# A change to a kernel

A Trainium2 kernel in raw Bass. Each change is traced through the code before it is run; then its result is given, and at the end why.

## The inputs

From the reference program:

~~~python
D_MODEL = 1024
BATCH = 1
SEQ = 1024
DEPTH = 1
DEC_BATCH = 8
DEC_SEQ = 8
PAST_LEN = 8192
PAGE_SIZE = 128
HEAD_DIM = 64
N_RET_HEADS = 8
N_ATT_HEADS = 8
RET_WIDTH = N_RET_HEADS * HEAD_DIM
ATT_WIDTH = N_ATT_HEADS * HEAD_DIM
MIX_WIDTH = RET_WIDTH + ATT_WIDTH
W_IN_COLS = 4 * RET_WIDTH + 3 * ATT_WIDTH
RET_CHUNK = 128
DIL_PATTERNS = ((128, 1), (512, 4), (2048, 16))
MAX_WINDOW = 2048
ATT_BLOCK = 128
N_BUCKETS = 32
MAX_DISTANCE = 2048
ROPE_BASE = 10000.0
D_FF = -(-8 * D_MODEL // (3 * 256)) * 256
NORM_EPS = 1e-6
GN_EPS = 1e-5
kernel_name = 'hymba_retention_dilated_swa_decoder_step'
_drawn_inputs = setup_inputs
def setup_inputs(seed: int = 0) -> dict:
    key = jax.random.key(seed)
    ks = jax.random.split(key, 20)
    f32 = jnp.float32
    L = min(MAX_WINDOW, PAST_LEN)
    nrm = lambda k, shape, s: jax.random.normal(k, shape, f32) * s
    gain = lambda k, shape: 1.0 + 0.05 * jax.random.normal(k, shape, f32)
    return {
        'x_prompt': nrm(ks[0], (BATCH, SEQ, D_MODEL), 1.0),
        'x_sample': nrm(ks[1], (DEC_BATCH, DEC_SEQ, D_MODEL), 1.0),
        'state_ret': nrm(ks[2], (DEPTH, DEC_BATCH, N_RET_HEADS, HEAD_DIM, HEAD_DIM), 1.0),
        'cache_k_win': nrm(ks[3], (DEPTH, DEC_BATCH, L, N_ATT_HEADS, HEAD_DIM), 1.0),
        'cache_v_win': nrm(ks[4], (DEPTH, DEC_BATCH, L, N_ATT_HEADS, HEAD_DIM), 1.0),
        'rel_bias': nrm(ks[5], (N_BUCKETS, N_ATT_HEADS), 0.5),
        'w_in': nrm(ks[6], (DEPTH, D_MODEL, W_IN_COLS), D_MODEL ** -0.5),
        'g_ret': gain(ks[7], (DEPTH, N_RET_HEADS, HEAD_DIM)),
        'w_out': nrm(ks[8], (DEPTH, MIX_WIDTH, D_MODEL), MIX_WIDTH ** -0.5),
        'g_pre_mix': gain(ks[9], (DEPTH, D_MODEL)),
        'g_post_mix': gain(ks[10], (DEPTH, D_MODEL)),
        'g_pre_ffn': gain(ks[11], (DEPTH, D_MODEL)),
        'g_post_ffn': gain(ks[12], (DEPTH, D_MODEL)),
        'w_gu': nrm(ks[13], (DEPTH, D_MODEL, 2 * D_FF), D_MODEL ** -0.5),
        'w_down': nrm(ks[14], (DEPTH, D_FF, D_MODEL), D_FF ** -0.5),
    }
def setup_inputs(seed=0):
    import zlib
    import numpy as np
    out = dict(_drawn_inputs(seed))
    spreads = {}
    factors = {}
    for name, (base, spread) in spreads.items():
        noise = np.random.default_rng([zlib.crc32(name.encode()), seed]).standard_normal(out[name].shape)
        drawn = base * np.exp(spread * noise) if base else spread * noise
        out[name] = __import__('jax').numpy.asarray(drawn.astype(out[name].dtype))
    for name, factor in factors.items():
        out[name] = (out[name] * factor).astype(out[name].dtype)
    return out
~~~

## The kernel

This version passes the check below. Parts that the changes do not touch are left out, as marked.

~~~python
import numpy as np
from contextlib import ExitStack
import concourse.bass as bass
from concourse import mybir
F32 = mybir.dt.float32
F32R = mybir.dt.float32r
ALU = mybir.AluOpType
ACT = mybir.ActivationFunctionType
AXX = mybir.AxisListType.X
D_MODEL, SEQ, DEC_B, DEC_T, PAST = 1024, 1024, 8, 8, 8192
HD, NH, NPAIR = 64, 8, 4
WID = NH * HD
# ... lines 13 to 17 left out
KT = D_MODEL // 128
PT = SEQ // 128
TT = PT + 1
# ... lines 21 to 36 left out
    rows = np.zeros((N_BUCKETS + 1,) + d.shape, np.float32)
    b = t5_bucket(np.maximum(d, 0))
    for n in range(N_BUCKETS):
        rows[n] = (b == n) & (c > 0)
    rows[N_BUCKETS] = np.where(c > 0, np.log(np.maximum(c, 1)), NEG)
# ... lines 42 to 76 left out
    rows = [16 * p + j for j in range(WIDE)]
    rows += [REST + 16 * (p // 4) + 8 + 2 * (p % 4) + j for j in range(2)]
    rows += [np.where(p < DEC_T, L + p, 10 * L)]
    rows = np.stack(rows)
# ... lines 81 to 99 left out
def known(t, value):
    return isinstance(t, int) and t == value
# ... lines 102 to 107 left out
        sb = lambda n, s: ctx.enter_context(nc.sbuf_tensor(n, s, F32))
        self.A = A
# ... lines 110 to 113 left out
        self.qk_landed, self.vg_landed = ([nc.alloc_semaphore(f"{n}_landed{i}") for i in range(2)] for n in ("qk", "vg"))
# ... lines 115 to 120 left out
    def load_qk(self, eng, z, t, par, rows=128):
        eng.dma_start(self.zr[0:rows, par, 0:2].rearrange("p a h d -> p (a h d)"),
                      z[bass.ds(t * 128, rows), 0:2 * WID]).then_inc(self.qk_landed[par], 16)
    def load_vg(self, eng, z, t, par, rows=128):
        eng.dma_start(self.zr[0:rows, par, 2:4].rearrange("p a h d -> p (a h d)"),
                      z[bass.ds(t * 128, rows), 2 * WID:4 * WID]).then_inc(self.vg_landed[par], 16)
def in_projection(nc, A, z, h_hi, h_lo, ident, kept, tab, ret):
    GROUPS = ZC // WID
    HK = KT // 2
# ... lines 130 to 133 left out
        sb = lambda n, s, d=F32: ctx.enter_context(nc.sbuf_tensor(n, s, d))
        ps = lambda n, s: ctx.enter_context(nc.psum_tensor(n, s, F32))
        sem = lambda n: nc.alloc_semaphore("p1_" + n)
        w_raw = sb("w_raw", [128, 2, HK, WID])
# ... lines 138 to 151 left out
        w_landed = [sem(f"w_landed{i}") for i in range(2)]
# ... lines 153 to 247 left out
                def evacuate(c, t):
                    n = tile_rows(t)
                    act.wait_ge(z_done, TT * c + t + 1)
                    if not isinstance(c, int) or c > 0 or t >= 3:
                        act.wait_ge(z_stored[t % 3], 48 * c + 16 * (t // 3))
                    act.copy(z_out[128 - n:128, t % 3, :], z_ps[t % 3][128 - n:128, :]).then_inc(z_evac, 1)
# ... lines 254 to 282 left out
                def normalise(t):
                    n = tile_rows(t)
                    dve.wait_ge(squared, t + 1)
                    dve.tensor_scalar(stat[0:n, 1, t:t + 1], stat[0:n, 0, t:t + 1], 1.0 / D_MODEL, EPS,
                                      ALU.mult, ALU.add).then_inc(mean_ready, 1)
                    dve.wait_ge(rstd_ready, t + 1)
                    dve.tensor_scalar(xn[0:n, t % 2, :], xt[0:n, t % 2, :], stat[0:n, 2, t:t + 1], None,
                                      ALU.mult).then_inc(xn_ready, 1)
# ... lines 291 to 368 left out
def by(t):
    return t + 2
def diagonal(t4, par):
    return t4[HD * par:HD * par + HD, :, HD * par:HD * par + HD]
class DistanceTables:
    K, KEYS = N_BUCKETS + 1, STILES * 128
    rows = staticmethod(lambda g: 66 if g == 2 else 99)
    def __init__(self, nc, ctx, A, tab, bias_p, bias_s):
        sb = lambda n, s, d=F32: ctx.enter_context(nc.sbuf_tensor(n, s, d))
        sem = lambda n: nc.alloc_semaphore("p0_" + n)
        self.A, self.tab, self.bias_p, self.bias_s = A, tab, bias_p, bias_s
# ... lines 380 to 383 left out
        self.ps = ctx.enter_context(nc.psum_tensor("table_ps", [128, 512], F32))
# ... lines 385 to 387 left out
    def load(self, sp):
        sp.wait_ge(self.ones_set, 1)
        for n in range(3):
            sp.dma_start(self.rel[n * self.K:n * self.K + N_BUCKETS, :], self.A["rel_bias"]).then_inc(self.landed, 16)
        sp.dma_start(self.whose[:, :], self.A["c_whose"]).then_inc(self.landed, 16)
# ... lines 393 to 431 left out
        sb = lambda n, s, d=F32: ctx.enter_context(nc.sbuf_tensor(n, s, d))
        ps = lambda n, s: ctx.enter_context(nc.psum_tensor(n, s, F32))
        sem = lambda n: nc.alloc_semaphore("p2_" + n)
# ... lines 435 to 438 left out
        qT = sb("qT2", [128, NPAIR, 128])
        kT = sb("kT2", [128, 2, NPAIR, 128])
# ... lines 441 to 443 left out
        S = sb("S", [128, 2, NPAIR, 128])
# ... lines 445 to 456 left out
        qk_landed, vg_landed, rope_landed, tab_landed = ret.qk_landed, ret.vg_landed, ret.rope_landed, ret.tab_landed
# ... lines 458 to 487 left out
                def store(t, par, rows=128):
                    sp.wait_ge(mix_ready, by(t))
                    sp.dma_start(mix[bass.ds(t * 128, rows), 0:WID], mixr[0:rows, par, :]).then_inc(mix_stored[par], 16)
# ... lines 491 to 495 left out
                def step(t, par):
                    if not known(t, PT - 1):
                        sp.wait_ge(qk_ready, by(t))
                        ret.load_qk(sp, z, t + 2, par, NS if known(t, SAMPLE - 2) else 128)
                    if not known(t, 0):
                        store(t - 1, 1 - par)
                        ret.load_vg(sp, z, t + 1, 1 - par, NS if known(t, SAMPLE - 1) else 128)
# ... lines 503 to 560 left out
                def step(t, par, i=0):
                    decayed_keys(t, 128, kdec)
                    cosine(t + 1, 1 - par, next_lap(t, i))
                    decayed_state(t, par)
                    if not known(t, 0):
                        gain(t - 1)
                        late(t - 1)
# ... lines 568 to 597 left out
                def step(t, par, i=0):
                    evacuate(t, 128)
                    if not known(t, 0):
                        square(t - 1)
                    swish_gate(t, par, lap(t, par, i))
# ... lines 603 to 776 left out
                    mm.then_inc(update_done, 1)
def load_pair(eng, z, q_n, k_n, qk_landed, p):
# ... lines 779 to 952 stand in the diff
    eng.dma_start(K[:, par, WIDE:WIDE + 2, :].rearrange("p j c -> p (j c)"), rest(rows)).then_inc(landed[par], 16)
    eng.dma_start(K[0:DEC_T, par, STILES - 1, :], z[bass.ds(SEQ + b * DEC_T, DEC_T), 5 * WID:6 * WID]).then_inc(landed[par], 16)
def load_values(eng, A, z, V, landed, b, g):
    rows = window(A["cache_v_win"], b)
    if g < 2:
        eng.dma_start(V[:, 4 * g:4 * g + 4, :].rearrange("p j c -> p (j c)"), wide(rows, 4 * g, 4)).then_inc(landed[g], 16)
    else:
        eng.dma_start(V[:, WIDE:WIDE + 2, :].rearrange("p j c -> p (j c)"), rest(rows)).then_inc(landed[g], 16)
        eng.dma_start(V[0:DEC_T, STILES - 1, :], z[bass.ds(SEQ + b * DEC_T, DEC_T), 6 * WID:7 * WID]).then_inc(landed[g], 16)
# ... lines 962 to 967 left out
def sample_attention(nc, A, z, mix, bias_s, ident, K, V, K_landed, V_landed, ahead):
    RING, C, GROUPS = 4, NH * DEC_T, 3
    KEYS = STILES * 128
# ... lines 971 to 981 left out
    with ExitStack() as ctx:
        sb = lambda n, s, d=F32: ctx.enter_context(nc.sbuf_tensor(n, s, d))
        ps = lambda n, s: ctx.enter_context(nc.psum_tensor(n, s, F32))
        sem = lambda n: nc.alloc_semaphore("p4_" + n)
        K_hi, K_lo = (sb(n, [128, NPAIR, STILES, 128], F32R) for n in ("K_hi", "K_lo"))
        V_hi, V_lo = (sb(n, [128, STILES, WID], F32R) for n in ("V_hi", "V_lo"))
        q_n, q_b = sb("q_n4", [NS, WID]), sb("q_b", [128, 2, NPAIR, DEC_T])
# ... lines 989 to 991 left out
        E, P_T = sb("E4", [128, KEYS]), sb("P_T4", [128, STILES, 2, C], F32R)
        mins, least = sb("mins", [128, GROUPS]), sb("least4", [128, 1])
        total, share = sb("total4", [128, 1]), sb("share4", [128, 1])
        own, sum_t = sb("own", [128, WID]), sb("sum_t", [128, 128])
        O, out = sb("O4", [128, WID]), sb("out4", [DEC_T, WID])
        T_ps = [ps(f"T4_ps{i}", [128, 4, 128]) for i in range(RING)]
        S_ps = [ps(f"S4_ps{i}", [128, 512]) for i in range(GROUPS)]
        O_ps = ps("O_ps4", [128, WID])
# ... lines 1000 to 1011 left out
        with nc.Block() as block:
# ... lines 1013 to 1022 left out
                def store(b):
                    sp.wait_ge(out_ready, by(b))
                    sp.dma_start(mix[bass.ds(SEQ + b * DEC_T, DEC_T), WID:2 * WID], out[:, :]).then_inc(stored, 16)
# ... lines 1026 to 1089 left out
                def exp(b):
                    act.wait_ge(least_ready, b + 1)
                    act.wait_ge(share_ready, by(b - 1))
                    act.activation(E[:, :], E[:, :], ACT.Exp, bias=least[:, 0:1], scale=-1.0,
                                   accum_out=total[:, 0:1]).then_inc(P_ready, 1)
# ... lines 1095 to 1104 left out
                def evacuate(b):
                    act.wait_ge(sum_done, by(b))
                    act.wait_ge(stored, 16 * b + 16)
                    act.copy(out[:, :], O_ps[0:DEC_T, :]).then_inc(out_ready, 1)
# ... lines 1109 to 1198 left out
            def _(pe):
                pe.sem_inc(V_done, GROUPS)
                pe.sem_inc(sum_done, 1)
                def free(b, i):
                    if not known(b, 0) or i >= RING:
                        pe.wait_ge(lo_ready, entry(b, i) - RING + 1)
# ... lines 1205 to 1273 left out
                for p in range(NPAIR):
                    mm = pe.transpose(O_ps[:, NS * p:NS * p + NS], q_n[:, 128 * p:128 * p + 128], ident[0:NS, 0:NS])
                mm.then_inc(q_turned, 1)
                pe.wait_ge(q_ready, 2)
# ... lines 1278 to 1284 stand in the diff
        ps = lambda n, s: ctx.enter_context(nc.psum_tensor(n, s, F32))
# ... lines 1286 to 1291 stand in the diff
        g_post, g_rows, gT = sb("g_post", [128, D_MODEL]), sb("g_rows5", [KT, 128]), sb("gT5", [128, KT])
        stat, mhalf = sb("stat5", [128, 6]), sb("mhalf5", [128, 1])
        m_ps = [ps(f"m5_ps{i}", [128, HK, 128]) for i in range(2)]
        x_ps = [ps(f"x5_ps{i}", [128, HK, 128]) for i in range(2)]
        y_ps = [ps(f"y5_ps{i}", [128, D_MODEL]) for i in range(2)]
        m_landed, x_landed, xm_stored = ([sem(f"{n}{i}") for i in range(2)] for n in ("m_landed", "x_landed", "xm_stored"))
# ... lines 1298 to 1300 left out
        (m_turned, m_hi_ready, m_lo_ready, y_done, y_squared, y_mean, y_rstd, y_ready, xm_ready, xm_squared, xm_mean,
         xm_rstd, xn_ready, x_turned, hg_ready, hi_ready, lo_ready) = map(
            sem, ("m_turned", "m_hi_ready", "m_lo_ready", "y_done", "y_squared", "y_mean", "y_rstd", "y_ready", "xm_ready",
                  "xm_squared", "xm_mean", "xm_rstd", "xn_ready", "x_turned", "hg_ready", "hi_ready", "lo_ready"))
# ... lines 1305 to 1324 stand in the diff
                    sp.wait_ge(xm_ready, by(t))
                    sp.dma_start(x_mid[bass.ds(t * 128, rows), :], xm[0:rows, par, :]).then_inc(xm_stored[par], 16)
                x_p = A["x_prompt"][0]
                sp.dma_start(g_rows[:, :], A["g_pre_ffn"][0].rearrange("(k p) -> k p", p=128)).then_inc(g_landed, 16)
                load(0, 0, x_p[0:128, :])
                for k in range(HK, KT):
                    sp.wait_ge(w_lo_ready, k - HK + 1)
# ... lines 1332 to 1341 stand in the diff
                store(S, 0, NS)
                sp.wait_ge(xm_stored[0], 80)
                sp.wait_ge(xm_stored[1], 64)
            @block.gpsimd
            def _(pool):
# ... lines 1347 to 1351 left out
                def residual(t, par, i=0):
# ... lines 1353 to 1362 left out
                def low(t, n=128):
                    for q in range(2):
                        pool.wait_ge(hi_ready, half(t, q))
# ... lines 1366 to 1379 stand in the diff
                for s in (m_hi_ready, y_squared, xm_squared):
                    act.sem_inc(s, 1)
                act.sem_inc(hi_ready, 2)
                def mix_high(t, par):
                    act.wait_ge(m_turned, by(t))
# ... lines 1385 to 1391 stand in the diff
                    act.wait_ge(xm_ready, by(t - 1))
                    act.activation(y[:, :], y_ps[par][:, :], ACT.Square, accum_out=stat[:, 0:1]).then_inc(y_squared, 1)
# ... lines 1394 to 1397 left out
                def high(t, n=128):
                    for q in range(2):
                        act.wait_ge(hg_ready, half(t, q))
                        act.copy(h_hi[:, HK * q:HK * q + HK, bass.ds(t * 128, n)], hg[:, q, :, 0:n]).then_inc(hi_ready, 1)
                def step(t, par, i=0):
                    if not known(t, S):
                        mix_high(t + 1, 1 - par)
                    square_y(t, par)
                    if not known(t, 0):
                        high(t - 1)
                    square_x(t, par)
# ... lines 1409 to 1416 left out
            def _(dve):
                for s in (m_lo_ready, y_mean, y_ready, xm_mean, xn_ready):
                    dve.sem_inc(s, 1)
                dve.sem_inc(hg_ready, 2)
                def mix_low(t, par):
# ... lines 1422 to 1428 stand in the diff
                    dve.tensor_scalar(stat[:, 1:2], stat[:, 0:1], 1.0 / D_MODEL, EPS, ALU.mult, ALU.add).then_inc(y_mean, 1)
                    dve.wait_ge(y_rstd, by(t))
                    dve.scalar_tensor_tensor(y[:, :], y_ps[par][:, :], stat[:, 2:3], g_post[:, :], ALU.mult, ALU.mult).then_inc(y_ready, 1)
# ... lines 1432 to 1442 left out
                def step(t, par, i=0):
                    if not known(t, S):
                        mix_low(t + 1, 1 - par)
                    scale_y(t, par)
                    if not known(t, 0):
                        gain(t - 1)
                    scale_x(t, par)
# ... lines 1450 to 1461 left out
            def _(pe):
                for s in (m_turned, y_done):
                    pe.sem_inc(s, 1)
                pe.sem_inc(x_turned, 2)
# ... lines 1466 to 1472 stand in the diff
                    pe.wait_ge(m_lo_ready, by(t))
                    pe.wait_ge(y_ready, by(t - 2)) if (not isinstance(t, int) or t >= 2) else None
# ... lines 1475 to 1482 left out
                def turn_x(t):
                    pe.wait_ge(xn_ready, by(t))
                    for q in range(2):
                        pe.wait_ge(hg_ready, half(t - 1, q))
                        for k in range(HK):
                            c = (HK * q + k) * 128
                            mm = pe.transpose(x_ps[q][:, k, :], xn[:, c:c + 128], ident[:, :])
# ... lines 1490 to 1504 stand in the diff
    HK, SUB, GROUP_D = KT // 2, 2, 2 * TT
    GROUPS = D_FF // (128 * SUB)
    CHUNKS = ((0, 364), (364, 362), (726, 362))
    UNITS = SUB * len(CHUNKS)
# ... lines 1509 to 1511 left out
    rows = lambda t: slice(128 - tile_rows(t), 128)
    whole = lambda t: 4 + GROUP_D * (GROUPS - 1) + 2 * t + 2
    with ExitStack() as ctx:
        sb = lambda n, s, d=F32: ctx.enter_context(nc.sbuf_tensor(n, s, d))
        ps = lambda n, s: ctx.enter_context(nc.psum_tensor(n, s, F32))
        sem = lambda n: nc.alloc_semaphore("p6_" + n)
# ... lines 1518 to 1698 left out
                def scale(t):
                    dve.wait_ge(rstd_ready, t + 1)
                    dve.scalar_tensor_tensor(acc[rows(t), t, :], acc[rows(t), t, :], stat[rows(t), 2, t:t + 1],
                                             g_post[rows(t), :], ALU.mult, ALU.mult).then_inc(scaled, 1)
# ... lines 1703 to 1771 left out
OUTPUTS = {
    "y_prompt": (1, SEQ, D_MODEL), "y_sample": (DEC_B, DEC_T, D_MODEL),
    "state_p": (1, 1, NH, HD, HD), "k_prompt": (1, 1, SEQ, NH, HD), "v_prompt": (1, 1, SEQ, NH, HD),
    "state_s": (1, DEC_B, NH, HD, HD), "ks_sample": (1, DEC_B, L, NH, HD), "vs_sample": (1, DEC_B, L, NH, HD),
}
# ... lines 1777 to 1786 stand in the diff
                in_projection(nc, A, z, h_hi, h_lo, ident, kept, tab, ret)
        sems = lambda name, n: [nc.alloc_semaphore(f"{name}{i}") for i in range(n)]
        qk_landed, padded = nc.alloc_semaphore("qk_landed"), nc.alloc_semaphore("padded")
        K_landed, V_landed, w_landed = sems("K_landed", 2), sems("V_landed", 3), sems("w_landed", KT // 2)
        with_2_3, with_2_4, with_3_4, with_4_5 = ExitStack(), ExitStack(), ExitStack(), ExitStack()
        hold = lambda life, side, name, shape, dtype=F32: life.enter_context(nc.sbuf_tensor(name, shape, dtype, side=side))
        bias_s = hold(with_2_4, "right", "bias_s", [128, STILES * 128])
        bias_p = hold(with_2_3, "left", "bias_p", [128, NH, SEQ])
        q_n, k_n = (hold(with_2_3, "left", n, [128, PT, 128]) for n in ("q_n", "k_n"))
        retention(nc, A, z, mix, ident, ret, A["state_p"][0, 0], A["state_s"][0], tab, bias_p, bias_s,
                  lambda sp: load_pair(sp, z, q_n, k_n, qk_landed, 0))
        K, V = hold(with_3_4, "right", "K", [128, 2, STILES, WID]), hold(with_3_4, "right", "V", [128, STILES, WID])
        def clear_padding(pool):
            for pad in (K[:, 0, STILES - 1, :], K[:, 1, STILES - 1, :], V[:, STILES - 1, :]):
                pool.memset(pad, 0.0).then_inc(padded, 1)
        def load_first_window(sp):
            sp.wait_ge(padded, 3)
# ... lines 1804 to 1810 stand in the diff
        load_w_out = lambda sp: [load_out_piece(sp, A, w_raw, w_landed, k) for k in range(KT // 2)]
        sample_attention(nc, A, z, mix, bias_s, ident, K, V, K_landed, V_landed, load_w_out)
        with_3_4.close()
# ... lines 1814 to 1820 stand in the diff
    import concourse.bacc as bacc
# ... lines 1822 to 1825 left out
    A = {n: nc.dram_tensor(n, a.shape, mybir.dt.from_np(a.dtype), kind="ExternalInput").ap() for n, a in arrays.items()}
    for n, shape in OUTPUTS.items():
        A[n] = nc.dram_tensor(n, shape, F32, kind="ExternalOutput").ap()
# ... lines 1829 to 1831 left out
~~~

## The check

Each version is built for the chip and then run in the instruction-level simulator with its race detector on. The run must end, and the outputs must be finite and agree with the reference within bounds. A version can fail by a data race, a semaphore race, a deadlock, NaN or inf, wrong values, a read of memory that it has not written, or a refusal by the build. The simulator fills memory that was never written with NaN and refuses most reads of bytes that still belong to an earlier tile.

## Change 1, to the kernel above

~~~diff
--- before.py
+++ after.py
@@ -779,174 +779,246 @@
     rows = z[0:SEQ, :].rearrange("(t p) c -> p t c", p=128)
     for n, dst in enumerate((q_n, k_n)):
         eng.dma_start(dst[:, :, :], rows[:, :, bass.ds((4 + n) * WID + p * 128, 128)]).then_inc(qk_landed, 16)
-def prompt_attention(nc, A, z, mix, bias, ident, q_n, k_n, qk_landed, clear, ahead):
-    UNITS = 2 * PT
-    at = lambda p, u: UNITS * p + u + 3
+class Region:
+    def __init__(self, nc, lo, hi):
+        self.nc, self.next, self.hi = nc, lo, hi
+    def __call__(self, name, shape, dtype=F32):
+        here = self.next
+        self.next += 4 * int(np.prod(shape[1:]))
+        assert self.next <= self.hi, name
+        return self.nc.alloc_sbuf_tensor_at(name, shape, dtype, offset=here)
+def prompt_attention(nc, A, z, mix_t, bias, ident, q_n, k_n, qk_landed, clear, ahead, spare):
+    UNITS, LAST = NPAIR * PT, NPAIR * PT - 1
+    RING, PER_PAIR = 3, 28
+    pair, tile = (lambda g: g // PT), (lambda g: g % PT)
+    parts = lambda g: 1 if tile(g) < 4 else 2
+    def turn_at(g, r, i):
+        p, t = pair(g), tile(g)
+        n = 4 + PER_PAIR * p + (2 * t if t < 4 else 8 + 4 * (t - 4)) + r * parts(g) + i
+        return n + 4 if t == PT - 1 and p < NPAIR - 1 else n
+    def prep_at(p, i):
+        return i if p == 0 else 4 + PER_PAIR * (p - 1) + 20 + i
+    on_act = lambda n: n % RING == RING - 1
+    act_count = lambda n: (n + 1) // RING
+    dve_count = lambda n: n + 1 - (n + 1) // RING
     with ExitStack() as ctx:
         sb = lambda n, s, d=F32: ctx.enter_context(nc.sbuf_tensor(n, s, d))
         ps = lambda n, s: ctx.enter_context(nc.psum_tensor(n, s, F32))
         sem = lambda n: nc.alloc_semaphore("p3_" + n)
-        v_all = sb("v_all", [128, PT, WID])
-        qT, kT = sb("qT", [128, SEQ]), sb("kT", [128, 2, SEQ])
-        S, P_T = sb("S3", [128, 2, SEQ]), sb("P_T", [128, 2, PT, 128])
-        O = sb("O", [128, PT, 128])
-        least, total, share = (sb(n, [128, UNITS]) for n in ("least", "total", "share"))
-        S_ps = [ps(f"S_ps{i}", [128, SEQ]) for i in range(2)]
-        T_ps = [ps(f"T_ps{i}", [128, 4, 128]) for i in range(2)]
-        O_ps, prep_ps = ps("O_ps", [128, 128]), ps("prep_ps", [128, 4, 128])
-        v_landed, prep_done, prep_ready = sem("v_landed"), sem("prep_done"), sem("prep_ready")
-        zeros_set, N_ready = sem("zeros_set"), sem("N_ready")
-        S_done, E_ready, P_ready, T_done, PT_low, PT_high, share_ready, V_done, O_ready = map(
-            sem, ("S_done", "E_ready", "P_ready", "T_done", "PT_low", "PT_high", "share_ready", "V_done", "O_ready"))
-        O_stored = sem("O_stored")
-        high = lambda p, u: PT * p + (u - PT) + 3
+        S, O_T = spare("S3", [128, 2, 2, SEQ]), spare("O_T", [128, 2, SEQ])
+        diag, rep = spare("diag", [128, 2, 2, 128]), spare("rep", [128, 256])
+        v_n = sb("v_n", [128, 2, PT, 128])
+        qT, kT = sb("qT", [128, SEQ]), sb("kT", [128, SEQ])
+        P_T = sb("P_T", [128, 2, 2, PT, 256])
+        least, total = (sb(n, [128, UNITS, 2]) for n in ("least", "total"))
+        ones = sb("ones", [128, HD])
+        S_ps = [ps(f"S_ps{r}", [128, SEQ]) for r in range(2)]
+        T_ps = [ps(f"T_ps{i}", [128, 4, 128]) for i in range(RING)]
+        O_ps = ps("O_ps", [128, 2, 256])
+        v_landed = [sem(f"v_landed{i}") for i in range(2)]
+        (act_evac, dve_evac, ones_set, S_done, E_ready, P_ready, T_done, diag_ready, rep_done, rep_ready,
+         V_done, O_ready, O_stored) = map(
+            sem, ("act_evac", "dve_evac", "ones_set", "S_done", "E_ready", "P_ready", "T_done", "diag_ready",
+                  "rep_done", "rep_ready", "V_done", "O_ready", "O_stored"))
         with nc.Block() as block:
             @block.sync
             def _(sp):
                 rows = z[0:SEQ, :].rearrange("(t p) c -> p t c", p=128)
                 def load_values(p):
-                    sp.dma_start(v_all[:, :, bass.ds(p * 128, 128)],
-                                 rows[:, :, bass.ds(6 * WID + p * 128, 128)]).then_inc(v_landed, 16)
-                def store(p):
-                    sp.wait_ge(O_ready, at(p, UNITS - 1))
-                    sp.dma_start(mix[0:SEQ, bass.ds(WID + p * 128, 128)].rearrange("(t p) c -> p t c", p=128),
-                                 O[:, :, :]).then_inc(O_stored, 16)
+                    if p >= 2:
+                        sp.wait_ge(V_done, 4 * (p - 1))
+                    sp.dma_start(v_n[:, p % 2], rows[:, :, 6 * WID + p * 128:6 * WID + p * 128 + 128]).then_inc(v_landed[p % 2], 16)
                 load_values(0)
+                load_values(1)
                 ahead(sp)
-                with sp.Fori(0, NPAIR - 1) as p:
-                    sp.wait_ge(v_landed, 16 * p + 16)
-                    sp.wait_ge(prep_done, 4 * p + 4)
-                    load_pair(sp, z, q_n, k_n, qk_landed, p + 1)
-                    load_values(p + 1)
-                    store(p)
-                store(NPAIR - 1)
+                for p in range(NPAIR):
+                    if p + 1 < NPAIR:
+                        sp.wait_ge(T_done, prep_at(p, 3) + 1)
+                        load_pair(sp, z, q_n, k_n, qk_landed, p + 1)
+                    if 1 <= p < NPAIR - 1:
+                        load_values(p + 1)
+                    sp.wait_ge(O_ready, 4 * p + 4)
+                    sp.dma_start(mix_t[p * 128:p * 128 + 128, 0:SEQ], O_T[:, p % 2]).then_inc(O_stored, 16)
                 sp.wait_ge(O_stored, 16 * NPAIR)
             @block.gpsimd
             def _(pool):
+                pool.memset(ones[:, :], 1.0).then_inc(ones_set, 1)
                 clear(pool)
+                for g in range(UNITS):
+                    for r in range(2):
+                        pool.wait_ge(P_ready, 2 * g + r + 1)
+                        if g >= 2:
+                            pool.wait_ge(rep_done, g - 1)
+                        pool.tensor_scalar(diag[:, g % 2, r], ident[:, :], total[:, g, r:r + 1], None,
+                                           ALU.mult).then_inc(diag_ready, 1)
             @block.scalar
             def _(act):
-                for s in (P_ready, PT_high, O_ready):
-                    act.sem_inc(s, 2)
-                act.sem_inc(prep_ready, 1)
-                def exp(p, u):
-                    n = (u // 2 + 1) * 128
-                    act.wait_ge(E_ready, at(p, u))
-                    act.activation(S[:, u % 2, 0:n], S[:, u % 2, 0:n], ACT.Exp, bias=least[:, u:u + 1], scale=-1.0,
-                                   accum_out=total[:, u:u + 1]).then_inc(P_ready, 1)
-                def evacuate(p, u):
-                    nt = u // 2 + 1
-                    if nt > 4:
-                        act.wait_ge(T_done, at(p, u))
-                        act.wait_ge(V_done, at(p, u - 2))
-                        act.copy(P_T[:, u % 2, 4:nt, :], T_ps[1][:, 0:nt - 4, :]).then_inc(PT_high, 1)
-                def scale(p, u):
-                    act.wait_ge(V_done, at(p, u))
-                    act.wait_ge(share_ready, at(p, u))
-                    if u == 0:
-                        act.wait_ge(O_stored, 16 * p)
-                    own = slice(HD * (u % 2), HD * (u % 2) + HD)
-                    act.activation(O[:, u // 2, own], O_ps[:, own], ACT.Copy, scale=share[:, u:u + 1]).then_inc(O_ready, 1)
-                def pair(p):
-                    for g in range(4):
-                        act.wait_ge(prep_done, 4 * p + g + 1)
-                        if g == 0:
-                            act.wait_ge(S_done, at(p - 1, UNITS - 1))
-                        src, cols = prep_ps[:].rearrange("c t p -> c (t p)"), slice(512 * (g % 2), 512 * (g % 2) + 512)
-                        if g < 2:
-                            act.mul(qT[:, cols], src, HD ** -0.5).then_inc(prep_ready, 1)
-                        else:
-                            act.copy(kT[0:HD, 0, cols], src[0:HD, :])
-                            act.copy(kT[HD:128, 1, cols], src[HD:128, :]).then_inc(prep_ready, 1)
-                    for u in range(UNITS + 2):
-                        if u < UNITS:
-                            exp(p, u)
-                        if 1 <= u <= UNITS:
-                            evacuate(p, u - 1)
-                        if u >= 2:
-                            scale(p, u - 2)
-                act.wait_ge(zeros_set, 1)
-                with act.Fori(0, NPAIR) as p:
-                    pair(p)
+                def exp(g, r):
+                    n = (tile(g) + 1) * 128
+                    act.wait_ge(E_ready, 2 * g + r + 1)
+                    act.activation(S[:, g % 2, r, 0:n], S[:, g % 2, r, 0:n], ACT.Exp, bias=least[:, g, r:r + 1], scale=-1.0,
+                                   accum_out=total[:, g, r:r + 1]).then_inc(P_ready, 1)
+                def evacuate(g):
+                    for r in range(2):
+                        for i in range(parts(g)):
+                            if on_act(turn_at(g, r, i)):
+                                n, top = turn_at(g, r, i), min(tile(g) + 1 - 4 * i, 4)
+                                act.wait_ge(T_done, n + 1)
+                                if g >= 4:
+                                    act.wait_ge(V_done, g // 2 - 1)
+                                act.copy(P_T[:, g // 2 % 2, r, 4 * i:4 * i + top, 128 * (g % 2):128 * (g % 2) + 128],
+                                         T_ps[n % RING][:, 0:top, :]).then_inc(act_evac, 1)
+                def prepare(p):
+                    for i in range(4):
+                        if on_act(prep_at(p, i)):
+                            n, cols = prep_at(p, i), slice(512 * (i % 2), 512 * (i % 2) + 512)
+                            act.wait_ge(T_done, n + 1)
+                            if p:
+                                act.wait_ge(S_done, PT * p)
+                            src = T_ps[n % RING][:].rearrange("c t n -> c (t n)")
+                            if i < 2:
+                                act.mul(qT[:, cols], src, HD ** -0.5).then_inc(act_evac, 1)
+                            else:
+                                act.copy(kT[:, cols], src).then_inc(act_evac, 1)
+                prepare(0)
+                exp(0, 0)
+                exp(0, 1)
+                for g in range(UNITS):
+                    if g < LAST:
+                        exp(g + 1, 0)
+                    evacuate(g)
+                    if tile(g) == PT - 2 and pair(g) < NPAIR - 1:
+                        prepare(pair(g) + 1)
+                    if g < LAST:
+                        exp(g + 1, 1)
             @block.vector
             def _(dve):
-                dve.memset(kT[:, :, :], 0.0).then_inc(zeros_set, 1)
-                for s in (N_ready, E_ready, PT_low, share_ready):
-                    dve.sem_inc(s, 2)
-                def scores(p, u):
-                    n = (u // 2 + 1) * 128
-                    dve.wait_ge(S_done, at(p, u))
-                    dve.wait_ge(T_done, at(p, u - 2))
-                    dve.scalar_tensor_tensor(
-                        S[:, u % 2, 0:n], S_ps[u % 2][:, 0:n], -1.0,
-                        bias[:, bass.ds(2 * p + u % 2, 1), SEQ - n:SEQ].rearrange("q h k -> q (h k)"),
-                        ALU.mult, ALU.subtract).then_inc(N_ready, 1)
-                    dve.wait_ge(N_ready, at(p, u))
-                    dve.tensor_reduce(least[:, u:u + 1], S[:, u % 2, 0:n], AXX, ALU.min).then_inc(E_ready, 1)
-                def evacuate(p, u):
-                    nt = min(u // 2 + 1, 4)
-                    dve.wait_ge(T_done, at(p, u))
-                    dve.wait_ge(V_done, at(p, u - 2))
-                    dve.tensor_copy(P_T[:, u % 2, 0:nt, :], T_ps[0][:, 0:nt, :]).then_inc(PT_low, 1)
-                def reciprocal(p, u):
-                    dve.wait_ge(P_ready, at(p, u))
-                    dve.wait_ge(O_ready, at(p, u - 2))
-                    dve.reciprocal(share[:, u:u + 1], total[:, u:u + 1]).then_inc(share_ready, 1)
-                with dve.Fori(0, NPAIR) as p:
-                    for u in range(UNITS + 1):
-                        if u < UNITS:
-                            scores(p, u)
-                        if u >= 1:
-                            evacuate(p, u - 1)
-                            reciprocal(p, u - 1)
+                def scores(g, r):
+                    n, h = (tile(g) + 1) * 128, 2 * pair(g) + r
+                    dve.wait_ge(S_done, g + 1)
+                    if g >= 2:
+                        dve.wait_ge(T_done, turn_at(g - 2, 1, parts(g - 2) - 1) + 1)
+                    dve.tensor_tensor_reduce(S[:, g % 2, r, 0:n], S_ps[r][:, 0:n], bias[:, h, SEQ - n:SEQ], -1.0, 3e38,
+                                             ALU.add, ALU.min, accum_out=least[:, g, r:r + 1]).then_inc(E_ready, 1)
+                def evacuate(g):
+                    for r in range(2):
+                        for i in range(parts(g)):
+                            if not on_act(turn_at(g, r, i)):
+                                n, top = turn_at(g, r, i), min(tile(g) + 1 - 4 * i, 4)
+                                dve.wait_ge(T_done, n + 1)
+                                if g >= 4:
+                                    dve.wait_ge(V_done, g // 2 - 1)
+                                dve.tensor_copy(P_T[:, g // 2 % 2, r, 4 * i:4 * i + top, 128 * (g % 2):128 * (g % 2) + 128],
+                                                T_ps[n % RING][:, 0:top, :]).then_inc(dve_evac, 1)
+                def prepare(p):
+                    for i in range(4):
+                        if not on_act(prep_at(p, i)):
+                            n, cols = prep_at(p, i), slice(512 * (i % 2), 512 * (i % 2) + 512)
+                            dve.wait_ge(T_done, n + 1)
+                            if p:
+                                dve.wait_ge(S_done, PT * p)
+                            src = T_ps[n % RING][:].rearrange("c t n -> c (t n)")
+                            if i < 2:
+                                dve.tensor_scalar(qT[:, cols], src, HD ** -0.5, None, ALU.mult).then_inc(dve_evac, 1)
+                            else:
+                                dve.tensor_copy(kT[:, cols], src).then_inc(dve_evac, 1)
+                def normalise(b):
+                    p = b // 4
+                    dve.wait_ge(rep_done, 2 * b + 2)
+                    dve.reciprocal(rep[:, :], O_ps[:, 1, :]).then_inc(rep_ready, 1)
+                    dve.wait_ge(rep_ready, b + 1)
+                    dve.wait_ge(V_done, b + 1)
+                    if p >= 2:
+                        dve.wait_ge(O_stored, 16 * (p - 1))
+                    dve.tensor_tensor(O_T[:, p % 2, 256 * (b % 4):256 * (b % 4) + 256], O_ps[:, 0, :], rep[:, :],
+                                      ALU.mult).then_inc(O_ready, 1)
+                prepare(0)
+                scores(0, 0)
+                scores(0, 1)
+                for g in range(UNITS):
+                    if g < LAST:
+                        scores(g + 1, 0)
+                        scores(g + 1, 1)
+                    evacuate(g)
+                    if tile(g) == PT - 2 and pair(g) < NPAIR - 1:
+                        prepare(pair(g) + 1)
+                    if g >= 2 and g % 2 == 0:
+                        normalise(g // 2 - 1)
+                normalise(UNITS // 2 - 1)
             @block.tensor
             def _(pe):
-                for s in (S_done, T_done, V_done):
-                    pe.sem_inc(s, 2)
-                def scores(p, u):
-                    n = (u // 2 + 1) * 128
-                    q0 = (u // 2) * 128
-                    pe.wait_ge(E_ready, at(p, u - 2))
+                def free(n):
+                    if n >= RING and on_act(n - RING):
+                        pe.wait_ge(act_evac, act_count(n - RING))
+                    elif n >= RING:
+                        pe.wait_ge(dve_evac, dve_count(n - RING))
+                def prepare(p):
+                    pe.wait_ge(qk_landed, 32 * p + 32)
+                    for i in range(4):
+                        n = prep_at(p, i)
+                        free(n)
+                        for t in range(4):
+                            mm = pe.transpose(T_ps[n % RING][:, t, :], (q_n, k_n)[i // 2][:, 4 * (i % 2) + t, :], ident[:, :])
+                        mm.then_inc(T_done, 1)
+                def scores(g):
+                    p, n, q0 = pair(g), (tile(g) + 1) * 128, tile(g) * 128
+                    if tile(g) == 0:
+                        pe.wait_ge(act_evac, act_count(prep_at(p, 3)))
+                        pe.wait_ge(dve_evac, dve_count(prep_at(p, 3)))
+                    if g:
+                        pe.wait_ge(E_ready, 2 * g)
                     for k in range(0, n, 512):
                         m = min(n, k + 512)
-                        mm = pe.matmul(S_ps[u % 2][:, k:m], qT[:, q0:q0 + 128], kT[:, u % 2, k:m], start=True, stop=True)
+                        for r in range(2):
+                            d = slice(HD * r, HD * r + HD)
+                            mm = pe.matmul(S_ps[r][:, k:m], qT[d, q0:q0 + 128], kT[d, k:m], start=True, stop=True)
                     mm.then_inc(S_done, 1)
-                def turn(p, u):
-                    pe.wait_ge(P_ready, at(p, u))
-                    pe.wait_ge(PT_low, at(p, u - 1))
-                    if u > PT:
-                        pe.wait_ge(PT_high, high(p, u - 1))
-                    for k in range(u // 2 + 1):
-                        mm = pe.transpose(T_ps[k // 4][:, k % 4, :], S[:, u % 2, k * 128:k * 128 + 128], ident[:, :])
-                    mm.then_inc(T_done, 1)
-                def values(p, u):
-                    nt = u // 2 + 1
-                    pe.wait_ge(PT_low, at(p, u))
-                    if u >= PT:
-                        pe.wait_ge(PT_high, high(p, u))
-                    pe.wait_ge(O_ready, at(p, u - 1))
-                    for k in range(nt):
-                        mm = pe.matmul(O_ps[:, :], P_T[:, u % 2, k, :], v_all[:, k, bass.ds(p * 128, 128)],
-                                       start=(k == 0), stop=(k == nt - 1))
+                def turn(g):
+                    for r in range(2):
+                        pe.wait_ge(P_ready, 2 * g + r + 1)
+                        for i in range(parts(g)):
+                            n = turn_at(g, r, i)
+                            free(n)
+                            for k in range(4 * i, min(tile(g) + 1, 4 * i + 4)):
+                                mm = pe.transpose(T_ps[n % RING][:, k % 4, :], S[:, g % 2, r, k * 128:k * 128 + 128], ident[:, :])
+                            mm.then_inc(T_done, 1)
+                def shares(g):
+                    pe.wait_ge(diag_ready, 2 * g + 2)
+                    if g >= 2:
+                        pe.wait_ge(rep_ready, g // 2)
+                    for r in range(2):
+                        mm = pe.matmul(O_ps[HD * r:HD * r + HD, 1, 128 * (g % 2):128 * (g % 2) + 128], ones[:, :], diag[:, g % 2, r],
+                                       start=True, stop=True)
+                    mm.then_inc(rep_done, 1)
+                def values(b):
+                    p, last = b // 4, 2 * (b % 4) + 1
+                    n = turn_at(2 * b + 1, 1, parts(2 * b + 1) - 1)
+                    pe.wait_ge(act_evac, act_count(n))
+                    pe.wait_ge(dve_evac, dve_count(n))
+                    pe.wait_ge(v_landed[p % 2], 16 * (p // 2) + 16)
+                    if b:
+                        pe.wait_ge(O_ready, b)
+                    for k in range(last + 1):
+                        c = 128 if k == last else 0
+                        for r in range(2):
+                            mm = pe.matmul(O_ps[HD * r:HD * r + HD, 0, c:256], v_n[:, p % 2, k, HD * r:HD * r + HD],
+                                           P_T[:, b % 2, r, k, c:256], start=(k == 0), stop=(k == last))
                     mm.then_inc(V_done, 1)
-                with pe.Fori(0, NPAIR) as p:
-                    pe.wait_ge(qk_landed, 32 * p + 32)
-                    for g in range(4):
-                        pe.wait_ge(prep_ready, 4 * p + g + 1)
-                        for t in range(4):
-                            mm = pe.transpose(prep_ps[:, t, :], (q_n, k_n)[g // 2][:, 4 * (g % 2) + t, :], ident[:, :])
-                        mm.then_inc(prep_done, 1)
-                    pe.wait_ge(prep_ready, 4 * p + 5)
-                    scores(p, 0)
-                    scores(p, 1)
-                    pe.wait_ge(v_landed, 16 * p + 16)
-                    for u in range(UNITS + 1):
-                        if u + 2 < UNITS:
-                            scores(p, u + 2)
-                        if u < UNITS:
-                            turn(p, u)
-                        if u >= 1:
-                            values(p, u - 1)
+                pe.wait_ge(ones_set, 1)
+                prepare(0)
+                scores(0)
+                for g in range(UNITS):
+                    if g < LAST:
+                        scores(g + 1)
+                    if g:
+                        shares(g - 1)
+                    if g >= 2 and g % 2 == 0:
+                        values(g // 2 - 1)
+                    turn(g)
+                    if tile(g) == PT - 2 and pair(g) < NPAIR - 1:
+                        prepare(pair(g) + 1)
+                shares(LAST)
+                values(UNITS // 2 - 1)
 def load_keys(eng, A, z, K, landed, b, par):
     rows = window(A["cache_k_win"], b)
     eng.dma_start(K[:, par, 0:WIDE, :].rearrange("p j c -> p (j c)"), wide(rows, 0, WIDE)).then_inc(landed[par], 16)
@@ -1278,7 +1350,7 @@
                 over_sequences(pe, step)
 def load_out_piece(eng, A, w_raw, w_landed, k):
     eng.dma_start(w_raw[:, k % (KT // 2), :], A["w_out"][0, k * 128:k * 128 + 128, :]).then_inc(w_landed[k % (KT // 2)], 16)
-def out_projection(nc, A, mix, x_mid, h_hi, h_lo, ident, w_raw, w_landed):
+def out_projection(nc, A, mix, mix_t, x_mid, h_hi, h_lo, ident, w_raw, w_landed):
     HK = KT // 2
     with ExitStack() as ctx:
         sb = lambda n, s, d=F32: ctx.enter_context(nc.sbuf_tensor(n, s, d))
@@ -1286,6 +1358,7 @@
         sem = lambda n: nc.alloc_semaphore("p5_" + n)
         w_hi, w_lo = sb("wo_hi", [128, KT, D_MODEL], F32R), sb("wo_lo", [128, KT, D_MODEL], F32R)
         m_n, x_n = sb("m_n", [128, 2, D_MODEL]), sb("x_n", [128, 2, D_MODEL])
+        m_T = m_n[:, :, WID:].rearrange("c s (p n) -> c s p n", p=NPAIR)
         m_hi, m_lo = sb("m_hi", [128, 2, KT, 128], F32R), sb("m_lo", [128, 2, KT, 128], F32R)
         y, xm, xn = sb("y5", [128, D_MODEL]), sb("xm", [128, 2, D_MODEL]), sb("xn5", [128, D_MODEL])
         hg = sb("hg5", [128, 2, HK, 128])
@@ -1305,20 +1378,24 @@
         half = lambda t, q: 2 * t + q + 3
         S = PT
         def over_tiles(eng, step):
-            step(0, 0)
-            step(1, 1)
-            with eng.Fori(1, PT // 2) as i:
-                for par in range(2):
-                    step(2 * i + par, par, i)
-            step(S, 0)
+            for t in range(TT):
+                step(t, t % 2, t // 2)
         with nc.Block() as block:
             @block.sync
             def _(sp):
                 def load(t, par, x_rows, rows=128):
-                    if not isinstance(t, int) or t >= 2:
+                    if t >= 2:
                         sp.wait_ge(m_turned, by(t - 2))
-                    sp.dma_start(m_n[0:rows, par, :], mix[bass.ds(t * 128, rows), :]).then_inc(m_landed[par], 16)
-                    if not isinstance(t, int) or t >= 2:
+                    if t == S:
+                        sp.wait_ge(m_lo_ready, by(t - 2))
+                        sp.dma_start(m_n[0:rows, par, :], mix[t * 128:t * 128 + rows, :]).then_inc(m_landed[par], 16)
+                    else:
+                        sp.dma_start(m_n[:, par, 0:WID], mix[t * 128:t * 128 + 128, 0:WID]).then_inc(m_landed[par], 16)
+                        if t >= 2:
+                            sp.wait_ge(m_lo_ready, by(t - 2))
+                        sp.dma_start(m_T[:, par], mix_t[:, t * 128:t * 128 + 128].rearrange("(p c) n -> c p n", c=128)
+                                     ).then_inc(m_landed[par], 16)
+                    if t >= 2:
                         sp.wait_ge(xm_ready, by(t - 2))
                     sp.dma_start(x_n[0:rows, par, :], x_rows).then_inc(x_landed[par], 16)
                 def store(t, par, rows=128):
@@ -1332,10 +1409,9 @@
                     load_out_piece(sp, A, w_raw, w_landed, k)
                 sp.dma_start(g_post[:, :], A["g_post_mix"][0].partition_broadcast(128)).then_inc(g_post_landed, 16)
                 load(1, 1, x_p[128:256, :])
-                with sp.Fori(0, PT // 2 - 1) as i:
-                    for par in range(2):
-                        load(2 * i + 2 + par, par, x_p[bass.ds(i * 256 + 256 + 128 * par, 128), :])
-                        store(2 * i + par, par)
+                for t in range(2, PT):
+                    load(t, t % 2, x_p[t * 128:t * 128 + 128, :])
+                    store(t - 2, t % 2)
                 load(S, 0, A["x_sample"].rearrange("b t d -> (b t) d"), NS)
                 store(PT - 2, 0)
                 store(PT - 1, 1)
@@ -1366,14 +1442,9 @@
                         cut = (slice(None), slice(HK * q, HK * q + HK), bass.ds(t * 128, n))
                         pool.tensor_tensor(h_lo[cut], hg[:, q, :, 0:n], h_hi[cut].bitcast(F32), ALU.subtract).then_inc(lo_ready, 1)
                 residual(0, 0)
-                residual(1, 1)
-                low(0)
-                with pool.Fori(1, PT // 2) as i:
-                    for par in range(2):
-                        residual(2 * i + par, par, i)
-                        low(2 * i + par - 1)
-                residual(S, 0)
-                low(S - 1)
+                for t in range(1, TT):
+                    residual(t, t % 2, t // 2)
+                    low(t - 1)
                 low(S, NS)
             @block.scalar
             def _(act):
@@ -1385,7 +1456,8 @@
                     if not isinstance(t, int) or t >= 2:
                         act.wait_ge(y_done, by(t - 2))
                     for q in range(2):
-                        x = act.copy(m_hi[:, par, HK * q:HK * q + HK, :], m_ps[q][:, :, :])
+                        src = m_T[:, par] if q and t < S else m_ps[q][:, :, :]
+                        x = act.copy(m_hi[:, par, HK * q:HK * q + HK, :], src)
                     x.then_inc(m_hi_ready, 1)
                 def square_y(t, par):
                     act.wait_ge(y_done, by(t))
@@ -1422,7 +1494,8 @@
                     dve.wait_ge(m_hi_ready, by(t))
                     for q in range(2):
                         cut = (slice(None), par, slice(HK * q, HK * q + HK))
-                        x = dve.tensor_tensor(m_lo[cut], m_ps[q][:, :, :], m_hi[cut].bitcast(F32), ALU.subtract)
+                        src = m_T[:, par] if q and t < S else m_ps[q][:, :, :]
+                        x = dve.tensor_tensor(m_lo[cut], src, m_hi[cut].bitcast(F32), ALU.subtract)
                     x.then_inc(m_lo_ready, 1)
                 def scale_y(t, par):
                     dve.wait_ge(y_squared, by(t))
@@ -1466,7 +1539,7 @@
                 def turn_mix(t, par, lap):
                     pe.wait_ge(m_landed[par], lap)
                     pe.wait_ge(m_lo_ready, by(t - 1))
-                    for k in range(KT):
+                    for k in range(KT if t == S else HK):
                         mm = pe.transpose(m_ps[k // HK][:, k % HK, :], m_n[:, par, 128 * k:128 * k + 128], ident[:, :])
                     mm.then_inc(m_turned, 1)
                 def project(t, par):
@@ -1490,15 +1563,14 @@
                         mm.then_inc(x_turned, 1)
                 def step(t, par, i=0):
                     if not known(t, S):
-                        lap = 16 if known(t, 0) else 32 if known(t, 1) else 16 * i + 16 + 16 * par
-                        turn_mix(t + 1, 1 - par, lap)
+                        turn_mix(t + 1, 1 - par, 32 * ((t + 1) // 2) + (16 if t + 1 == S else 32))
                     project(t, par)
                     if not known(t, 0):
                         turn_x(t - 1)
                 pe.wait_ge(g_landed, 16)
                 pe.transpose(x_ps[0][:, 0, 0:KT], g_rows[:, :], ident[0:KT, 0:KT]).then_inc(g_turned, 1)
                 pe.wait_ge(g_ready, 1)
-                turn_mix(0, 0, 16)
+                turn_mix(0, 0, 32)
                 over_tiles(pe, step)
                 turn_x(S)
 def ffn(nc, A, z, x_mid, h_hi, h_lo, kept):
@@ -1777,10 +1849,13 @@
 def hymba_layer(nc, A):
     scratch = lambda n, s: nc.dram_tensor(n, s, F32, kind="Internal").ap()
     z, mix = scratch("z_scratch", [NTOK, ZC]), scratch("mix_scratch", [NTOK, D_MODEL])
+    mix_t = scratch("mix_t_scratch", [WID, SEQ])
     x_mid, tab = scratch("x_mid_scratch", [NTOK, D_MODEL]), scratch("tab_scratch", [NH, TAB_ROWS, TABW])
     kept = nc.alloc_semaphore("kept")
     with nc.sbuf_tensor("ident", [128, 128], F32) as ident, ExitStack() as for_retention:
+        spare_from = nc.sbuf_base
         ret = RetentionInputs(nc, for_retention, A)
+        spare_to = nc.sbuf_base
         with nc.cleanup_on_exit():
             with nc.sbuf_tensor("h_hi", [128, KT, NTOK], F32R) as h_hi, \
                  nc.sbuf_tensor("h_lo", [128, KT, NTOK], F32R) as h_lo:
@@ -1804,7 +1879,8 @@
             load_keys(sp, A, z, K, K_landed, 0, 0)
             for g in range(3):
                 load_values(sp, A, z, V, V_landed, 0, g)
-        prompt_attention(nc, A, z, mix, bias_p, ident, q_n, k_n, qk_landed, clear_padding, load_first_window)
+        prompt_attention(nc, A, z, mix_t, bias_p, ident, q_n, k_n, qk_landed, clear_padding, load_first_window,
+                         Region(nc, spare_from, spare_to))
         with_2_3.close()
         for_retention.close()
         w_raw = hold(with_4_5, "left", "wo_raw", [128, KT // 2, D_MODEL])
@@ -1814,7 +1890,7 @@
         with_2_4.close()
         with nc.sbuf_tensor("h2_hi", [128, KT, NTOK], F32R, side="right") as h_hi, \
              nc.sbuf_tensor("h2_lo", [128, KT, NTOK], F32R, side="right") as h_lo:
-            out_projection(nc, A, mix, x_mid, h_hi, h_lo, ident, w_raw, w_landed)
+            out_projection(nc, A, mix, mix_t, x_mid, h_hi, h_lo, ident, w_raw, w_landed)
             with_4_5.close()
             ffn(nc, A, z, x_mid, h_hi, h_lo, kept)
 def kernel(**inputs):
~~~

### Trace

1. The diff, in order.
 - `Region` places tensors at fixed SBUF offsets.
 - `prompt_attention` is rewritten. Its unit g is (pair, tile), with two heads r. PSUM: `S_ps` 2×2 banks, `T_ps` ring of 3, `O_ps` [128, 2, 256] fp32. New semaphores include `act_evac`, `dve_evac`, `diag_ready`, `rep_done`, `rep_ready`. Output goes to `mix_t`.
 - `out_projection` reads the attention half already transposed (`m_T`), unrolls its loops and changes the `m_landed` counts.
 - `hymba_layer` adds `mix_t`, `spare_from` and `spare_to`.

2. PSUM space. `S_ps` takes 4 banks, `T_ps` 3, and `O_ps` 2·256·4 = 2048 bytes, which is one bank: 8 in all. Halves 0 (values) and 1 (replicated sums) of `O_ps` therefore share one bank.

3. SBUF space.
 - The old tensors take 16384+4096+8192+8192+8192+4096+192 = 49344 bytes. The new ones take 8192+4096+4096+32768+512+256 = 49920, so growth is 576.
 - The spare region needs 16384+8192+2048+1024 = 27648. `zr` alone is 16384 of the retention inputs; the rest stands in left-out lines, so the total cannot be formed.

4. Do the T ring numbers match PE order?
 - `prepare(0)` takes 0..3. Pair 0: tile 0 takes 4,5; tile 3 takes 10,11; tile 4 takes 12..15; tile 6 takes 20..23.
 - `prep_at(1, i)` = 24..27, and tile 7 takes 24+4 = 28..31. Pair 1 starts at 32 = 4+28.
 - In pair 3, tile 7 takes 108..111 with no prepare before it. Counts by n%3 then agree with `free`, since both evacuators run in rising n.

5. Can the engines block each other?
 - PE at g does `scores(g+1)`, `shares(g-1)`, perhaps values, then `turn(g)`. DVE does `scores(g+1)` before `evacuate(g)`; ACT does `exp(g+1,0)` first and `exp(g+1,1)` last.
 - `turn(g)` needs `P_ready` 2g+2, from the previous ACT trip.
 - At g=6, `prepare(1)` waits on ACT and DVE for `S_done` 8, given by `scores(7)` earlier in that PE trip. `scores(8)` at g=7 needs those evacuations, which both engines issue in trip 6.
 - At g=3, `shares(2)` needs `rep_ready` 1, from DVE trip 2, which needs only `turn(2)`. No cycle appears.

6. Are all bytes of `P_T` written before `values` reads them? For b=0, last=1: k=0 reads columns 0:256, written by g=0 and g=1; k=1 reads only 128:256, written by g=1. For b=3, last=7, tile 6 writes k 0..6 and tile 7 writes 0..7. Overwriting for b=2 waits `V_done` ≥ 1 at g=4. The data is complete.

7. Score matmuls use row tiles 0:64 and 64:128. Different row tiles of one tiling mode must not write one PSUM bank and quadrant at once; r selects separate tensors `S_ps[r]`, two banks each, so they stay apart. The values and sums matmuls use all 128 rows and separate column tiles, for which the Trainium skill allows one bank.

8. Does `start=True` in shares clear a values group midway? On PE `values(b)` issues its whole group with no shares inside, and matmuls complete in program order. Clearing bits leaves data alone, so finished values survive.

9. Who orders DVE reads of `O_ps` against PE writes to the same bank? Take normalise(0). The read `dve.reciprocal(rep[:, :], O_ps[:, 1, :])` waits `rep_done` 2, and PE goes from `shares(1)` to `values(0)` without waiting `rep_ready`. At g=2, though, DVE first runs `evacuate(2)`: n=9 is on DVE, waits `T_done` 10, and `turn(2)` follows `values(0)` on PE. That closes this pair in the loop.

10. Next is the multiply, reading `O_ps[:, 0, :]` after `rep_ready` 1. `shares(2)` at g=3 waits `diag_ready` 6 and `pe.wait_ge(rep_ready, g // 2)` = 1. That level arrives when the reciprocal ends, before the multiply has read. `scores(4)` before it waits `E_ready` 8, from DVE's `scores(3, 1)`, earlier than normalise(0). `diag_ready` 6 comes from P of unit 2, also earlier. Nothing makes `shares(2)` wait for `O_ready` 1; only `values(1)` does. So PE writes half 1, partitions 0..127, while DVE may be reading half 0 of the same bank. The bytes are disjoint, but the Trainium skill's PSUM page says a TensorE write and a VectorE access to one bank and quadrant collide even at disjoint columns.

11. The tail lacks the cover of step 9. After the loop PE runs `shares(LAST)` then `values(UNITS // 2 - 1)`, with no `turn` between.
 - DVE finishes `evacuate(31)`, then `normalise(15)` waits `rep_done` 32 and reads `O_ps[:, 1, :]`.
 - `values(15)` waits the evacuations up to n=111. 111%3 = 0, so DVE does the last one. It also waits `v_landed` and `O_ready` 15, all met by then or earlier.
 - The same DVE evacuation releases both sides. Sixteen matmuls write half 0 as the reciprocal reads half 1. No `rep_ready` 16 is awaited on PE, so the order is open and the overlap is likely.

12. Remaining places.
 - `load_pair(p+1)` waits the last prepare transposes. `load_values(2)` waits `V_done` 4. `O_T` of pair 2 waits `O_stored` 16. These hold.
 - `pool.tensor_scalar` touches SBUF only, so it is legal. The `diag` slot waits `rep_done` g-1.
 - `tensor_tensor_reduce` has one PSUM input. It computes -(score+bias) with a min, the same value as before.

13. `m_landed`: tile u needs 32·(u//2)+32, as two DMAs of 16 land per tile; tile 8 needs 128+16 = 144. `m_T` is overwritten only after `m_lo_ready` by(t-2), and that subtract follows the ACT copy through `m_hi_ready`. `turn_mix` waits both DMAs before raising `m_turned`, so the direct `m_T` reads are covered.

14. Weighing: the counts and data flow hold, but the shared `O_ps` bank is unguarded between `shares(2b)` and the multiply of block b-1, and in the tail between `values(15)` and the reciprocal. The first is met at unit 3. The region size and the new allocator call remain unseen. The forecast is a PSUM bank conflict on `O_ps`, reported as a race.

Verdict before the run: it fails with a data race (chance of passing: 27 in 100).

### Result

The version failed with a data race.

~~~text
PsumBankConflict: PSUM bank conflict (core 0): DVE READ(O_ps) and the earlier PE WRITE(O_ps) both use PSUM bank 7, partitions 0-31, and nothing orders them: the earlier instruction is PE instruction #1966 and engine DVE is only synchronized with PE instructions through #1961.
Prior Instruction I-3632 :  PE Matmult wait:S[p3_rep_ready]>=1 out=[dt.float32@O_ps_set+256:[[512, 64], [1, 128]]] in=[dt.float32@diag_2591_set:[[512, 128], [1, 128]], dt.float32@ones_set:[[64, 128], [1, 64]]] start_tensor_calc=True stop_tensor_calc=True tile_size=(128, 64) tile_position=(0, 0) 
Current Instruction I-3099 : DVE TensorTensor wait:S[p3_V_done]>=1 out=[dt.float32@O_T_2590_set:[[2048, 128], [1, 256]]] in=[dt.float32@O_ps_set:[[512, 128], [1, 256]], dt.float32@rep_2592_set:[[256, 128], [1, 256]]] op=AluOpType.mult  update:S[p3_O_ready]++1
~~~

## Trying a fix

Step 10 found it: PE #1966, waiting `rep_ready` 1, is `shares(2)`; I-3099 is the multiply of `normalise(0)`. `shares` needs `O_ready`. Step 11's tail slip is mended by awaiting `V_done` first. Step 12 did not look at the order of the stores on `O_stored`; SP is made to wait between them.

~~~diff
--- before.py
+++ after.py
@@ -838,4 +838,6 @@
                     if 1 <= p < NPAIR - 1:
                         load_values(p + 1)
+                    if p:
+                        sp.wait_ge(O_stored, 16 * p)
                     sp.wait_ge(O_ready, 4 * p + 4)
                     sp.dma_start(mix_t[p * 128:p * 128 + 128, 0:SEQ], O_T[:, p % 2]).then_inc(O_stored, 16)
@@ -926,7 +928,7 @@
                     p = b // 4
                     dve.wait_ge(rep_done, 2 * b + 2)
+                    dve.wait_ge(V_done, b + 1)
                     dve.reciprocal(rep[:, :], O_ps[:, 1, :]).then_inc(rep_ready, 1)
                     dve.wait_ge(rep_ready, b + 1)
-                    dve.wait_ge(V_done, b + 1)
                     if p >= 2:
                         dve.wait_ge(O_stored, 16 * (p - 1))
@@ -986,5 +988,5 @@
                     pe.wait_ge(diag_ready, 2 * g + 2)
                     if g >= 2:
-                        pe.wait_ge(rep_ready, g // 2)
+                        pe.wait_ge(O_ready, g // 2)
                     for r in range(2):
                         mm = pe.matmul(O_ps[HD * r:HD * r + HD, 1, 128 * (g % 2):128 * (g % 2) + 128], ones[:, :], diag[:, g % 2, r],
~~~

Both DVE reads of `O_ps` now follow `values(b)`, and `shares(2b+2)` waits for the multiply. No cycle appears: PE issues `values(b)` before `turn(2b+2)`, and `normalise(b)` needs nothing from the PE trip after that. The tail gives `rep_done` 32 and `V_done` 16 without waiting for `normalise(15)`. The store wait counts 16, 32 and 48. The remaining risk is a hidden fault in the new `m_T` path or in left-out lines. Chance of passing: 85 in 100.

The patched version passed the check.

The patch cures the fault: the run confirms that `shares` waiting on `O_ready` and `normalise` reading after `V_done` leave no `O_ps` conflict in the simulator; the patched version was not run on a chip. The tail wait and the `O_stored` wait were not tested alone. Given up are the overlaps of `shares` with the multiply, of the last reciprocal with `values(15)`, and of successive stores.

## Why change 1 failed

The deciding rule is the Trainium skill's PSUM page: a TensorE write and a VectorE read in one bank and quadrant collide even at disjoint columns. By that page a chip is harmed whenever the two overlap, with `PSUM_COLLISION` and mostly wrong data read. Before the change `O_ps` held one result with one reader, the scalar engine, and PE's `values` waited `O_ready` of the unit before, so each write followed the last read of the bank.

The trace in hindsight. The forecast was right. Step 10 decided it, and its pair is the one in the message.

Step 5 says `rep_ready` 1 comes from DVE trip 2, "which needs only `turn(2)`". That trip also awaits `S_done` 4 and `rep_done` 2, both from PE work issued before `turn(2)`, so no cycle follows.

Step 11's tail fault stands in the printed code but no message reported it. The patched version lacks it, since the last reciprocal now waits `V_done` 16.

Step 12 looked at the level of `O_stored` 16 but not at who may supply it. No message reported a fault there, and the patched version makes SP wait between the stores.

Step 3 left the region total open because lines are left out. The run got past allocation, so that doubt is settled. Step 12's reading of the `tensor_tensor_reduce` arguments rested on a guess, and the patched version, which keeps the call, supports it by passing.

To carry over. When a change puts two PSUM results in one bank and quadrant, check that each TensorE write there is ordered, before or after, against every VectorE or ScalarE access to that bank and quadrant, whichever columns each touches. Here `shares` had to wait for the multiply, and the last reciprocal had to wait for `values(15)` or the reverse.
